# A change to a kernel

A Trainium2 kernel in raw Bass. Each change is traced through the code before it is run; then its result is given, and at the end why.

## The inputs

From the reference program:

~~~python
D_MODEL = 1024
BATCH = 1
SEQ = 1024
DEPTH = 1
DEC_BATCH = 8
DEC_SEQ = 8
PAST_LEN = 4096
PAGE_SIZE = 128
MLA_HEADS = 8
NOPE_DIM = 64
ROPE_DIM = 32
V_DIM = 64
Q_LORA = 384
KV_LORA = 256
MLA_WIDTH = MLA_HEADS * V_DIM
MLA_SCALE = (NOPE_DIM + ROPE_DIM) ** -0.5
ROPE_THETA = 10000.0
Q_BLOCK = 128
CONV_DIM = D_MODEL // 2
CONV_WIDTH = 3
MEM_LEN = 256
X_HEADS = 4
X_HEAD_DIM = 128
X_WIDTH = X_HEADS * X_HEAD_DIM
X_SCALE = X_HEAD_DIM ** -0.5
N_BRANCH = 3
NORM_EPS = 1e-6
DEEPNORM_ALPHA = (2 * DEPTH) ** 0.25
DEEPNORM_BETA = (8 * DEPTH) ** -0.25
NEG_INF = -1e30
SPLIT_SIZES = (Q_LORA, KV_LORA, ROPE_DIM, MLA_WIDTH,
               CONV_DIM, CONV_DIM, CONV_DIM, CONV_DIM,
               X_WIDTH, X_WIDTH, N_BRANCH * D_MODEL)
IN_COLS = int(sum(SPLIT_SIZES))
SPLIT_POINTS = tuple(int(v) for v in np.cumsum(SPLIT_SIZES)[:-1])
kernel_name = "hybrid_mla_shortconv_memxattn_step"
~~~

The reference program's inputs, by name, type and shape:

~~~text
x_prompt: float32 [1, 1024, 1024]
x_sample: float32 [8, 8, 1024]
mem_prompt: float32 [1, 256, 1024]
cache_ckv: float32 [1, 320, 128, 256]
cache_kr: float32 [1, 320, 128, 32]
cache_conv: float32 [1, 8, 2, 512]
cache_mem_k: float32 [1, 8, 256, 4, 128]
cache_mem_v: float32 [1, 8, 256, 4, 128]
page_table: int32 [8, 32]
w_in: float32 [1, 1024, 7328]
q_norm_g: float32 [1, 384]
kv_norm_g: float32 [1, 256]
w_uq: float32 [1, 384, 768]
w_uk: float32 [1, 256, 8, 64]
w_uv: float32 [1, 256, 8, 64]
conv_w: float32 [1, 3, 512]
w_mk: float32 [1, 1024, 512]
w_mv: float32 [1, 1024, 512]
w_p_mla: float32 [1, 512, 1024]
w_p_conv: float32 [1, 512, 1024]
w_p_x: float32 [1, 512, 1024]
w_o: float32 [1, 1024, 1024]
ln_g: float32 [1, 1024]
ln_b: float32 [1, 1024]
~~~

## The kernel

This version passes the check below. Parts that the changes do not touch are left out, as marked.

~~~python
from contextlib import ExitStack
import numpy as np
import concourse.bass as bass
from concourse import mybir
F32 = mybir.dt.float32
F32R = mybir.dt.float32r
I32 = mybir.dt.int32
ALU = mybir.AluOpType
ACT = mybir.ActivationFunctionType
AX = mybir.AxisListType.X
P = 128
BANK = 512
# ... lines 13 to 15 left out
SEQ, DECB, DECS, MEM = 1024, 8, 8, 256
CONV_W = 3
NS = DECB * DECS
T = SEQ + NS
NPT = SEQ // P
NT = NPT + 1
PAST, PAGE = 4096, 128
NPAGES = PAST // PAGE
H, NOPE, ROPE, VD = 8, 64, 32, 64
QK = NOPE + ROPE
HALF = ROPE // 2
QL, KVL = 384, 256
QT, CT = QL // P, KVL // P
MLAW, CONVD, XH, XD = H * VD, D // 2, 4, 128
XW = XH * XD
LAT = QL + KVL + ROPE
# ... lines 32 to 35 left out
NEG = -1e30
# ... lines 37 to 65 left out
def project_latents(nc, ps, a, k, at):
# ... lines 67 to 76 left out
    k["uq"], k["ukv"] = m("p2_uq", [P, QT, H * QK]), m("p2_kv", [P, 2, CT, H * VD])
# ... lines 78 to 86 left out
    assert w_at + 4 * (2 * QT * H * QK + 4 * CT * H * VD) <= w_at + 8 * KT * LAT
    m = Map(nc, w_at)
    k["uqh"], k["uql"] = m("p2_uqh", [P, QT, H * QK], F32R), m("p2_uql", [P, QT, H * QK], F32R)
    k["kvh"], k["kvl"] = m("p2_kvh", [P, 2, CT, H * VD], F32R), m("p2_kvl", [P, 2, CT, H * VD], F32R)
# ... lines 91 to 96 left out
    krt, krs = m("p2_krt", [P, NT, ROPE]), m("p2_krs", [P, NT, ROPE])
    k["kr"] = m("p2_kr", [P, NT, ROPE])
# ... lines 99 to 108 left out
    def t_place(n):
        return (n % (NGR // 2)) // 2, n // (NGR // 2), slice(n % 2 * GW, (n % 2 + 1) * GW)
    w_in = a["w_in"][0]
    with ExitStack() as c:
# ... lines 113 to 118 left out
        blank = f32(wlq[:, KT - 1, 0:BANK])
# ... lines 120 to 130 left out
        def _(sp):
# ... lines 132 to 140 left out
            def t_store(n):
                z, _ = t_set(n)
                kt, pp, cols = t_place(n)
                cols = slice(pp * PW + cols.start, pp * PW + cols.stop)
# ... lines 145 to 147 left out
            def b_store(n):
                blk, part, pp = n // 4, n // 2 % 2, n % 2
                kh, th = ((0, 0), (1, 0), (1, 1))[blk]
                tiles = -((2 * pp + th + 1) * -PW // P)
                sp.wait_ge((xh_done, xl_done)[part], tiles)
                src = (xh, xl)[part][:, kh * KH:(kh + 1) * KH, (2 * pp + th) * PW:(2 * pp + th + 1) * PW]
# ... lines 154 to 202 left out
        def _(pe):
            def turn(i):
# ... lines 205 to 218 left out
            def latents(i, chunks):
                r, b = rows(i), 4 + 2 * (i % 2)
                tok = slice(i * P, i * P + r)
# ... lines 222 to 226 left out
                for t in chunks:
# ... lines 228 to 236 left out
                    for n, (out, x, w) in enumerate(products):
                        on = dict(start=(t == 0 and n == 0), stop=(t == KT - 1 and n == len(products) - 1),
                                  skip_group_check=(i == NT - 1))
# ... lines 240 to 249 left out
            turn(0)
            turn(1)
            latents(0, [0])
            idle_products(1)
            for t in range(KT):
# ... lines 255 to 257 left out
                if t == 3 or t == 5:
                    turn(2 + (t - 3) // 2)
            for i in range(2, NT):
                latents(i, range(KT))
                if i + 2 < NT:
                    turn(i + 2)
# ... lines 264 to 267 left out
            for h in range(XH):
                for n, (t0, tn) in enumerate(PIECES):
# ... lines 270 to 272 left out
                    wc = slice(h * P, (h + 1) * P)
# ... lines 274 to 335 left out
        def _(dve):
# ... lines 337 to 342 left out
            def x_lo(i):
# ... lines 344 to 346 left out
                tok = slice(i * P, i * P + r)
# ... lines 348 to 350 left out
            def make(n):
# ... lines 352 to 356 left out
                elif n < 4:
# ... lines 358 to 424 left out
            for tt, r in ((slice(0, NPT), P), (slice(NPT, NT), NS)):
                dve.tensor_tensor(krt[0:r, tt], raw[0:r, tt], k["cos"][0:r, tt], ALU.mult)
                dve.tensor_tensor(krs[0:r, tt, 0:HALF], raw[0:r, tt, HALF:ROPE], k["sin"][0:r, tt, 0:HALF], ALU.mult)
                dve.tensor_tensor(krs[0:r, tt, HALF:ROPE], raw[0:r, tt, 0:HALF], k["sin"][0:r, tt, HALF:ROPE],
# ... lines 429 to 437 left out
        def _(pool):
            for u in range(NW):
                hi, lo, t = halves(u)
                pool.wait_ge(wh_done, u + 1)
                mine = slice(0, CUT if u < KT else XW)
# ... lines 443 to 449 left out
def key_ends(k, u):
    cols = slice(u // 4 * BANK, (u // 4 + 1) * BANK)
    _, _, kh, kl = k["split"]
    return k["kT"][:, u % 4, cols], kh[0:NOPE, 0, cols], kl[0:NOPE, 0, cols]
def key_bank(u):
    return 7 if u == 7 else 6
def keys_product(pe, ps, k, u):
    tokens = slice(u // 4 * BANK, (u // 4 + 1) * BANK)
    pair = slice(u % 4 * P, (u % 4 + 1) * P)
    for t in range(CT):
        for n, (w, x) in enumerate(((k["kvh"], k["gh"]), (k["kvl"], k["gh"]), (k["kvh"], k["gl"]))):
            last = pe.matmul(ps[:, key_bank(u), :], w[:, 0, t, pair], x[:, t, tokens],
                             start=(t == 0 and n == 0), stop=(t == CT - 1 and n == 2))
    last.then_inc(k["k_done"], 1)
def keep_keys(nc, ps, k, u):
    nc.scalar.wait_ge(k["k_done"], u + 1)
    return nc.scalar.activation(key_ends(k, u)[0], ps[:, key_bank(u), :], ACT.Copy).then_inc(k["k_kept"], 1)
def make_qkv(nc, ps, a, k, at, block):
    uqh, uql, kvh, kvl, kr, tok = k["uqh"], k["uql"], k["kvh"], k["kvl"], k["kr"], k["tok"]
    assert at <= k["qkv_at"] - 4 * (2 * QT * H * QK + 4 * CT * H * VD)
    ch = Map(nc, at)("p2_ch", [P, 2, QT, P], F32R)
    m = Map(nc, k["qkv_low"])
    t1, t2 = m("p2_t1", [P, H, ROPE]), m("p2_t2", [P, H, ROPE])
    cl = m("p2_cl", [P, 2, QT, P], F32R)
    assert m.at <= k["high"]
    gh, gl = k["gh"], Map(nc, k["qkv_at"])("p2_gl", [P, CT, SEQ], F32R)
    k["gl"] = gl
    m = Map(nc, k["qkv_at"] + 2 * 4 * 2 * (QT + CT) * P)
    qh, ql = m("p3_qh", [QK, 2, SEQ], F32R), m("p3_ql", [QK, 2, SEQ], F32R)
    kh, kl = m("p3_kh", [QK, 2, SEQ], F32R), m("p3_kl", [QK, 2, SEQ], F32R)
    k["split"] = qh, ql, kh, kl
    k["split_at"] = k["qkv_at"] + 2 * 4 * 2 * (QT + CT) * P
# ... lines 482 to 484 left out
    with ExitStack() as c:
# ... lines 486 to 489 left out
        q_kept, k_kept, v_kept = sem("q_kept"), sem("k_kept"), sem("v_kept")
        k |= {"k_done": k_done, "k_kept": k_kept, "v_kept": v_kept, "qkv_turned": turned}
# ... lines 492 to 495 left out
        def head_ends(n):
            part = HEAD_PARTS[n]
            cols = slice((part % 2) * BANK, (part % 2 + 1) * BANK)
            bank = (2, 3, 0, 1)[n]
            if part < 2:
                return ps[0:QK, bank, :], [qh[:, 0, cols]], [ql[:, 0, cols]]
            return (ps[0:ROPE, bank, :], [kh[NOPE:QK, s, cols] for s in range(2)],
                    [kl[NOPE:QK, s, cols] for s in range(2)])
# ... lines 504 to 513 left out
        def _(pe):
            def turn(p):
# ... lines 516 to 520 left out
                for t in range(QT + CT):
# ... lines 522 to 524 left out
                if i == NPT:
                    last = pe.transpose(ps[0:ROPE, 2 * s + 1, CT * P:CT * P + r], kr[0:r, i, :], k["ident"][0:r, 0:r])
                last.then_inc(turned, 1)
            def queries(p):
# ... lines 529 to 533 left out
                for half in range(2):
                    cols = slice(half * 4 * QK, (half + 1) * 4 * QK)
                    for t in range(QT):
# ... lines 537 to 542 left out
                        for n, (out, x, w) in enumerate(products):
                            last = pe.matmul(ps[0:out, (4 if p else 6) + half, 0:4 * QK], x, w[:, t, cols],
                                             start=(t == 0 and n == 0), stop=(t == QT - 1 and n == len(products) - 1),
                                             skip_group_check=(p == 0))
                last.then_inc(q_done, 1)
            def values(p):
# ... lines 549 to 552 left out
                tokens = slice((p - 1) * P, p * P)
                for t in range(CT):
                    for n, (x, w) in enumerate(((gh, kvh), (gh, kvl), (gl, kvh))):
                        last = pe.matmul(ps[:, 7, :], x[:, t, tokens], w[:, 1, t, :],
                                         start=(t == 0 and n == 0), stop=(t == CT - 1 and n == 2))
                last.then_inc(v_done, 1)
            def keys(u):
                if u:
                    pe.wait_ge(k_kept, u)
# ... lines 562 to 573 left out
            turn(0)
            for p in range(LAST):
                turn(p + 1)
# ... lines 577 to 591 left out
        def _(act):
            def hi(p):
# ... lines 594 to 599 left out
                c1 = ps[:, 2 * s + 1, 0:CT * P].rearrange("p (t w) -> p t w", w=P)
# ... lines 601 to 603 left out
                else:
                    nc.scalar.activation(k["cnT"][:, :, :], c1[:, :, 0:r], ACT.Copy)
                    last = nc.scalar.activation(k["krT"][:, :], ps[0:ROPE, 2 * s + 1, CT * P:CT * P + r], ACT.Copy)
                last.then_inc(ch_done, 1)
            def keep_q(p):
# ... lines 609 to 611 left out
                if p == 0:
                    for half in range(2):
                        cols = slice(half * 4 * QK, (half + 1) * 4 * QK)
# ... lines 615 to 620 left out
                for half in range(2):
                    cols = slice(half * 4 * QK, (half + 1) * 4 * QK)
# ... lines 623 to 657 left out
        def _(dve):
            def lo(p):
# ... lines 660 to 664 left out
                c1 = ps[:, 2 * s + 1, 0:CT * P].rearrange("p (t w) -> p t w", w=P)
                low = cl[:, s, :, 0:r] if p else ch[:, s, :, NS:2 * NS]
                last = dve.tensor_tensor(low, c0[:, :, 0:r], f32(ch[:, s, :, 0:r]), ALU.subtract)
                if p:
                    tokens = slice((p - 1) * P, p * P)
                    last = dve.tensor_tensor(gl[:, :, tokens], c1, f32(gh[:, :, tokens]), ALU.subtract)
                last.then_inc(cl_done, 1)
            def rope(p):
                i = order[p]
                r = rows(i)
                if p == 0:
                    dve.wait_ge(q_low_kept, 1)
                    for half in range(2):
                        cols = slice(half * 4 * QK, (half + 1) * 4 * QK)
# ... lines 679 to 685 left out
                cos = k["cos"][0:r, i, :].unsqueeze(1).broadcast_to([r, H, ROPE])
                sin = k["sin"][0:r, i, :].unsqueeze(1).broadcast_to([r, H, ROPE])
                dve.tensor_tensor(t1[0:r], qr, cos, ALU.mult)
                dve.tensor_tensor(t2[0:r, :, 0:HALF], qr[:, :, HALF:ROPE], sin[:, :, 0:HALF], ALU.mult)
                dve.tensor_tensor(t2[0:r, :, HALF:ROPE], qr[:, :, 0:HALF], sin[:, :, HALF:ROPE], ALU.mult).then_inc(q_rope, 1)
# ... lines 691 to 715 left out
def prompt_attention(nc, ps, a, k, at, block):
# ... lines 717 to 719 left out
    m = Map(nc, at)
    qh, ql, kh, kl = k["split"]
    PR, PT, LAG = 8, 4, 3
    QB = 2 * P
    pr = m("p3_pr", [P, PR, SEQ])
    pt = m("p3_pt", [P, PT, BANK])
    low = m("p3_low", [VD, 2, QB])
    nmax, tot, rec = m("p3_nmax", [P, PR]), m("p3_tot", [P, PR]), m("p3_rec", [P, PR])
    assert m.at <= k["split_at"]
    blocks = [(h, j) for h in range(H) for j in BLOCKS]
    NB = len(blocks)
    units = [(h, 2 * j + e) for h, j in blocks for e in range(2)]
    NU = len(units)
    n_chunks = lambda n: units[n][1] // 4 + 1
    BANKS = (0, 2, 0, 1, 2, 0, 2, 3)
    bank_of = lambda n: BANKS[n % NPT]
    after = lambda n: n - (2, 2, 2, 3, 3, 2, 2, 3)[n % NPT]
# ... lines 737 to 743 stand in the diff
            return []
        return [[("chunk", g - g % 4 + b, m) for b, m in pair] for pair in PAIRS[g % 4]]
    def chunks(g):
        return [item for pair in pairs(g) for item in pair]
    by_pe = lambda g: [item for item in turns(g) if item[2] < 2]
    ring = []
    for g in range(NB + LAG):
        ring += chunks(g - LAG)[:2] + by_pe(g) + chunks(g - LAG)[2:]
    place = {r: p for p, r in enumerate(ring)}
    chunk_no = {r: c for c, r in enumerate([r for r in ring if r[0] == "chunk"])}
    turn_no = {r: c for c, r in enumerate([r for g in range(NB) for r in turns(g)])}
    block_end = [place[("chunk", g, j)] + 1 for g, (_, j) in enumerate(blocks)]
    def members(item):
        _, g, m = item
        h, j = blocks[g]
        both = [(2 * m, 0), (2 * m, 1), (2 * m + 1, 0), (2 * m + 1, 1)]
        return both if m < j else [both[0], both[1], both[3]]
    with ExitStack() as c:
# ... lines 762 to 768 left out
        k_kept, v_kept = k["k_kept"], k["v_kept"]
        def wait_out(eng, item):
            if item[0] == "turn":
                eng.wait_ge(lo_done, turn_no[item] + 1)
            else:
                eng.wait_ge((pt_act, pt_dve)[chunk_no[item] % 2], chunk_no[item] // 2 + 1)
        def turn_ends(item):
            _, n, part = item
            cols = slice((part % 2) * BANK, (part % 2 + 1) * BANK)
            if part < 2:
                return ps[0:QK, 4 + place[item] % 2, :], qh[:, n % 2, cols], ql[:, n % 2, cols]
            raw = k["kT"][n % 2 * NOPE:(n % 2 + 1) * NOPE, n // 2, cols]
            return raw, kh[0:NOPE, n % 2, cols], kl[0:NOPE, n % 2, cols]
# ... lines 782 to 786 left out
            sp.wait_ge(k["qkv_turned"], NT)
            sp.dma_start(k["mem"][:, :, :], a["mem_prompt"][0].rearrange("(t p) d -> p t d", p=P)).then_inc(mem_in, 16)
            sp.dma_start(k["w_mk"][:, :, :], a["w_mk"][0].rearrange("(t p) n -> p t n", p=P)).then_inc(w_mk_in, 16)
            sp.wait_ge(mem_in, 16)
            sp.wait_ge(w_mk_in, 16)
        @block.tensor
        def _(pe):
            def turn(item):
                _, n, part = item
                p = place[item]
                if p >= 2:
                    wait_out(pe, ring[p - 2])
                for j in range(4):
                    i = (part % 2) * 4 + j
                    src = k["q"][:, i, n * QK:(n + 1) * QK]
                    last = pe.transpose(ps[0:QK, 4 + p % 2, j * P:(j + 1) * P], src, k["ident"][:, :])
                last.then_inc(turned, 1)
# ... lines 804 to 810 stand in the diff
                    last = pe.transpose(ps[:, 4 + p % 2, x * P:(x + 1) * P],
                                        pr[:, (2 * g + e) % PR, kt * P:(kt + 1) * P], k["ident"][:, :])
                last.then_inc(turned, 1)
            def scores(n):
                h, i = units[n]
                s, b = h % 2, bank_of(n)
                if h and n % NPT == 0:
                    pe.wait_ge(lo_done, 4 * h - 1)
                elif h and n % NPT == 2:
                    pe.wait_ge(lo_done, 4 * h)
                if n >= 2:
                    pe.wait_ge(exped, after(n) + 1)
                elif n == 0:
                    pe.wait_ge(k["h_low"], len(HEAD_PARTS))
                    pe.wait_ge(k["first_low"], 2)
                q = slice(i * P, (i + 1) * P)
                for ck in range(i // 4 + 1):
                    k0, kn = ck * BANK, min(BANK, (i + 1) * P - ck * BANK)
                    for j, (x, w) in enumerate(((qh, kh), (qh, kl), (ql, kh))):
                        last = pe.matmul(ps[:, b + ck, 0:kn], x[:, s, q], w[:, s, k0:k0 + kn],
                                         start=(j == 0), stop=(j == 2))
                last.then_inc(scored, 1)
            def values(item):
# ... lines 834 to 837 left out
                if c == 0:
                    pe.wait_ge(k_kept, H)
# ... lines 840 to 842 left out
                on = dict(start=(m == 0), stop=(m == j))
                pe.matmul(ps[0:VD, 6 + g % 2, 0:QB], k["v"][:, 2 * m, h, :], pt[:, c % PT, 0:QB], **on)
                q0 = 0 if m < j else P
                last = pe.matmul(ps[VD:2 * VD, 6 + g % 2, q0:QB], k["v"][:, 2 * m + 1, h, :],
                                 pt[:, c % PT, QB:2 * QB - q0], **on)
                last.then_inc(valued, 1)
            behind = []
            for g in range(NB + LAG):
                if g < NB:
                    scores(2 * g)
                if not pairs(g - LAG):
                    scores(2 * g + 1)
                    for item in by_pe(g):
                        turn(item)
                if g == 0:
                    pe.wait_ge(k_kept, 6)
                    keys_product(pe, ps, k, 6)
# ... lines 860 to 865 stand in the diff
                    if x == 0 and g < NB:
                        scores(2 * g + 1)
                    if x == 0:
                        for item in by_pe(g):
                            turn(item)
                    for item in behind:
                        values(item)
                    behind = pair
            for item in behind:
                values(item)
        @block.scalar
        def _(act):
            def high(item):
                if item[2] < 2:
                    act.wait_ge(turned, place[item] + 1)
                else:
                    act.wait_ge(k_kept, H // 2 + item[1] // 2 + 1)
# ... lines 883 to 908 left out
            for g in range(NB + LAG + 1):
                mine = [item for item in chunks(g - LAG) if chunk_no[item] % 2 == 0]
                if 1 <= g <= NB and g != 2:
# ... lines 912 to 916 left out
                if g < NB:
# ... lines 918 to 927 left out
        def _(dve):
# ... lines 929 to 964 left out
            for g in range(NB + LAG + 1):
                mine = [item for item in chunks(g - LAG) if chunk_no[item] % 2 == 1]
                if 1 <= g <= NB:
                    recip(2 * g - 2)
                if g < NB:
# ... lines 970 to 972 left out
                if 1 <= g <= NB:
                    recip(2 * g - 1)
                if g < NB:
# ... lines 976 to 989 left out
G = NPAGES // 4
NG = DECB * G
S, LAG, AHEAD, NSC, IN_FLIGHT = 4, G, 6, G + 4, 4
# ... lines 993 to 995 left out
def decode_space(nc, k, at):
    e = {}
    m = Map(nc, at)
    e["qlat"], e["qrope"] = m("p5_qlat", [P, CT, DECB, H * DECS]), m("p5_qrope", [P, DECB, H * DECS])
    e["mask"] = m("p5_mask", [H * DECS, DECB, NS])
    e["rows"], e["rot_rows"] = m("p5_rows", [P, NR, 2], I32), m("p5_rot_rows", [P, NR], I32)
    e["row_in"] = m("p5_row_in", [P, 1])
    e["raw_r"] = m("p5_rawr", [P, RAWR, ROTK * ROPE])
    e["raw_r_end"] = m.at
    e["end"] = k["top"] + 4 * QT * H * QK - 4 * ROWK * NAT * KVL
# ... lines 1006 to 1010 left out
    e["q_rows"] = Map(nc, k["q_rows_at"])("p5_q_rows", [P, 2, KVL // 32, H * DECS])
# ... lines 1012 to 1014 left out
    e["kT"], e["rT"] = m("p5_kT", [P, 2 * S, 4, KVL // 32, 32]), m("p5_rT", [P, 2 * S, 4, 32])
    return e
KEYS_EARLY = (7, 11, 15, 19, 23, 27, 32, 32)
def key_slot(n):
    return (n + S) % (2 * S)
def raw_slot(h):
    return (h + NAT - 2) % NAT
def turn_key_group(dve, e, n):
    h, part = n // 2, slice(n % 2 * 4, n % 2 * 4 + 4)
# ... lines 1024 to 1026 left out
def turn_rotary(dve, e, n):
# ... lines 1028 to 1030 left out
    return dve.transpose(e["rT"][:, x:x + 2].rearrange("p x a w -> p (x a w)"),
                         e["raw_r"][:, r % RAWR, half * ROWK * ROPE:(half + 1) * ROWK * ROPE])
# ... lines 1033 to 1050 left out
def cross_prompt(nc, ps, a, k, at, e, clear_old, block):
# ... lines 1052 to 1054 left out
    wuk, qlat, qrope = k["ukv"][:, 0], e["qlat"], e["qrope"]
# ... lines 1056 to 1059 left out
    pr, pt = m("p4_pr", [P, PR, MEM]), m("p4_pt", [P, 2, MT, BANK])
    wukT, qsT = m("p5_wukT", [NOPE, H, KVL]), m("p5_qsT", [NOPE, H, NS])
# ... lines 1062 to 1066 left out
    assert m.at <= TOP - 4 * 2 * CT * H * VD
# ... lines 1068 to 1071 left out
    with ExitStack() as c:
# ... lines 1073 to 1085 left out
        e["prompt_y"], e["prompt_out"], e["prompt_units"] = y_kept, o_done, NU // 4
        @block.sync
        def _(sp):
# ... lines 1089 to 1096 left out
            for t in range(CT):
                for z in range(4):
                    sp.dma_start(k["q_kept"][:, :, 4 * t + z, :].rearrange("b r w -> r b w"),
                                 qlat[32 * z:32 * (z + 1), t, :, :]).then_inc(q_stored, 16)
            sp.wait_ge(q_stored, 16 * 4 * CT)
# ... lines 1102 to 1109 left out
        def _(pe):
# ... lines 1111 to 1129 left out
            for h in range(H):
# ... lines 1131 to 1133 left out
            for t in range(CT):
                for j in range(H // 2):
# ... lines 1136 to 1141 left out
            for t in range(CT):
# ... lines 1143 to 1157 left out
            def scores(n):
                i, h = units[n]
                if n >= 3:
                    pe.wait_ge(exped, n - 2)
                pe.matmul(ps[:, n % 3, 0:MEM], k["qx"][:, h, i * P:(i + 1) * P], kT[:, h, :],
                          start=True, stop=True).then_inc(scored, 1)
# ... lines 1164 to 1183 left out
            for n in range(NU + 6):
                if n < NU:
                    scores(n)
# ... lines 1187 to 1191 left out
        def _(act):
# ... lines 1193 to 1225 left out
            def keep_y(f):
                i, h = units[4 * f]
                act.wait_ge(o_done, f + 1)
                nc.scalar.activation(k["y_x"][:, h, i * P:i * P + BANK], ps[:, 5 + f % 2, :], ACT.Copy).then_inc(y_kept, 1)
# ... lines 1230 to 1237 left out
        def _(dve):
            by_seq = lambda x: x.rearrange("p b (h w) -> p h b w", w=DECS)
            def mem_low(z):
                dve.wait_ge(mh_done, z + 1)
                cols = slice(2 * z, 2 * z + 2)
# ... lines 1243 to 1254 left out
            for j in range(4):
                last = dve.tensor_copy(by_seq(qrope[j * ROPE:(j + 1) * ROPE]),
                                       q[NOPE:QK].rearrange("p h (b w) -> p h b w", w=DECS))
            last.then_inc(q_kept, 1)
            dve.wait_ge(uk_turned, 1)
            for z in range(2):
                for t in range(CT):
# ... lines 1262 to 1275 left out
            for t in range(CT):
                last = dve.tensor_copy(by_seq(qlat[:, t]),
                                       ps[:, LAT_BANK[t], :].rearrange("p (h b w) -> p h b w", b=DECB, w=DECS))
# ... lines 1279 to 1335 left out
def late_space(nc, k, e, at, dec_at):
# ... lines 1337 to 1342 left out
    assert m.at <= at + 4 * (2 * NT * ROPE + CT * NS + NS + KVL) == dec_at
# ... lines 1344 to 1362 left out
def decode_attention(nc, ps, a, k, at, e, late, clear_old, block):
    R = H * DECS
    HK = BANK // 2
    NB = KVL // 32
    raw_c, raw_r, raw_in, raw_r_in = e["raw_c"], e["raw_r"], e["raw_in"], e["raw_r_in"]
    qlat, qrope, mask, wuv = e["qlat"], e["qrope"], e["mask"], k["ukv"][:, 1]
    q_rows, q_in = e["q_rows"], e["q_in"]
    kT, rT = e["kT"], e["rT"]
    m = Map(nc, at + 8 * S * P * (NB + 1))
# ... lines 1372 to 1374 left out
    ptn = m("p5_ptn", [NS, 2, R])
    gmax, nmax, mh = m("p5_gmax", [P, DECB, G + 2]), m("p5_nmax", [P, 2]), m("p5_mh", [P, 2])
    tots, tot, rec = m("p5_tots", [P, 2, G + 1]), m("p5_tot", [P, 2]), m("p5_rec", [P, 2])
    tlow, tsum = m("p5_tlow", [R, 2]), m("p5_tsum", [R, 2])
    on, pair_id = m("p5_on", [P, KVL]), m("p5_pair_id", [P, R])
    oT = m("p5_oT", [P, CT, H, NS])
    SIDE = 4
    def bank_at(n):
        return 4 if n // S == 1 else 0
    def probs_at(p):
        return 5 + p // 2 % 2, pt[:, p // 2 % 2]
    def acc(b):
        return 0 if b == DECB - 1 else 7
    assert m.at <= k["kv_at"]
    with ExitStack() as c:
        sem = lambda n: k["sem"]("p5_" + n)
        keys_done, scored, s_done = e["keys_done"], sem("scored"), sem("s_done")
        side_turned, side_kept, cleared = sem("side_turned"), sem("side_kept"), sem("cleared")
        upper, shifted, low_max, maxed, exped = (sem("upper"), sem("shifted"), sem("low_max"), sem("maxed"),
                                                 sem("exped"))
        tot_done, tot_shift, tot_sum, rec_low, recd = (sem("tot_done"), sem("tot_shift"), sem("tot_sum"),
                                                       sem("rec_low"), sem("recd"))
        p_turned, pt_done, pv_done = sem("p_turned"), sem("pt_done"), sem("pv_done")
        o_normed, o_turned, o_placed = sem("o_normed"), sem("o_turned"), sem("o_placed")
        rest_kept = sem("rest_kept")
        y_done, q6_clear = sem("y_done"), sem("q6_clear")
        prompt_y, prompt_out = e["prompt_y"], e["prompt_out"]
        new_scored, new_kept, new_maxed = sem("new_scored"), sem("new_kept"), sem("new_maxed")
        new = ps[0:R, bank_at(S), S * 64:S * 64 + NS]
        def own_keys(x):
            step = NS + DECS
            flat = x.rearrange("p b w -> p (b w)")
            body = flat[:, 0:(DECB - 1) * step].rearrange("p (b w) -> p b w", w=step)
            return body[:, :, 0:DECS], flat[:, (DECB - 1) * step:]
        @block.sync
        def _(sp):
            for b in range(2, DECB):
                sp.wait_ge(scored, (b - 1) * G // S)
                load_queries(sp, k, e, b)
                if b >= DECB - KV_EARLY:
                    x = b - (DECB - KV_EARLY)
                    sp.wait_ge(keys_done, NH - 9 + 3 * x)
                    load_mem(sp, a, late["kv"][:, x], x, k["kv_early"][x])
            mid = list(range(KV_EARLY, KV_EARLY + KV_MID))
            for blk, part in X_EARLY:
                if mid and late["x_free"](blk, part) >= NG - LAG:
                    sp.wait_ge(scored, NG // S)
                    for b in mid:
# ... lines 1423 to 1427 left out
        def _(pe):
            def turn_side(j):
# ... lines 1430 to 1434 left out
                last = pe.transpose(ps[0:NS, SIDE, 0:R], sn[:, j, :], k["ident"][0:R, 0:R])
# ... lines 1436 to 1440 left out
            def turn_out(b):
                pe.wait_ge(o_normed, b + 1)
                for t in range(CT):
                    last = pe.matmul(ps[:, SIDE, (1 + t) * R:(2 + t) * R], on[:, t * P:(t + 1) * P], pair_id[:, :],
                                     start=True, stop=True)
                return last
            def scores(n, part):
                b = n // G
                x = key_slot(n)
                cols = lambda i, f: ps[f * R:(f + 1) * R, bank_at(n) + i, 0:S * 64].rearrange("p (x w a) -> p x a w", x=S, a=2)
                if 0 in part:
                    pe.wait_ge(q_in[b % 2], 64 * (b // 2 + 1))
                    if n == S:
                        pe.wait_ge(rest_kept, 1)
                    else:
                        pe.wait_ge(s_done, S if n == 2 * S else n)
                    pe.wait_ge(keys_done, n // 2 + 2)
                for d in part:
                    for f in range(2):
                        for i in range(4):
                            rows = slice(32 * i, 32 * (i + 1))
                            last = pe.matmul(cols(i, f), q_rows[rows, b % 2, d, :],
                                             kT[rows, x:x + S, 2 * f:2 * f + 2, d, :], start=(d == 0), stop=False,
                                             tile_position=(32 * i, f * R))
                if NB - 1 not in part:
                    return
                for f in range(2):
                    for i in range(4):
                        rows = slice(32 * i, 32 * (i + 1))
# ... lines 1470 to 1484 stand in the diff
                    pe.wait_ge(pt_done, p // 2 - 1)
                for w in range(4):
                    last = pe.transpose(ps[:, probs_at(p)[0], w * P:(w + 1) * P],
                                        sc[:, (p + w // 2) % NSC, w % 2:HK:2],
                                        k["ident"][:, :])
                last.then_inc(p_turned, 1)
            def values(n):
                b, g = n // G, n % G
                pe.wait_ge(pt_done, n // 2 + 1)
                to, held = acc(b), probs_at(n - n % 2)[1]
                if g == 0:
                    pe.wait_ge(side_kept, b + 1)
                    if 0 < b < DECB - 1:
                        pe.wait_ge(o_normed, b)
                for f in range(2):
                    for e in range(2):
                        last = pe.matmul(ps[e * R:(e + 1) * R, to, 0:KVL], held[:, n % 2, f, e * R:(e + 1) * R],
                                         raw_c[:, raw_slot(n // 2), 4 * (n % 2) + 2 * e + f, :], start=(g == 0 and f == 0),
                                         stop=(g == G - 1 and f == 1))
                    if g == 0 and f == 0:
                        for z in range(2):
                            own = slice(z * KVL // 2, (z + 1) * KVL // 2)
                            pe.matmul(ps[z * R:(z + 1) * R, to, own], ptn[:, b % 2, :], k["cn"][:, own], start=False,
                                      stop=False, tile_position=(0, z * R))
                last.then_inc(pv_done, 1)
            def pair(p):
                values(p)
                values(p + 1)
# ... lines 1513 to 1528 stand in the diff
                elif p > 0 and p % G == 0:
                    scores(n, range(NB // 2))
                    turn_side(p // G)
                    turn_probs(p)
                    scores(n, range(NB // 2, NB))
                else:
                    scores(n, range(NB))
                if p >= 0:
                    turn_probs(p + 2)
                    pair(p)
                    if p % G == 0:
                        turn_probs(p + 4)
                    pair(p + 2)
            turn_side(DECB - 1)
            turn_probs(NG - G)
            for p in range(NG - G, NG, 2):
                if p + 2 < NG:
# ... lines 1546 to 1553 left out
            for h in range(H):
                for t in range(CT):
                    last = pe.matmul(ps[0:VD, 7, h * NS:(h + 1) * NS], wuv[:, t, h * VD:(h + 1) * VD], oT[:, t, h, :],
                                     start=(t == 0), stop=(t == CT - 1))
            last.then_inc(y_done, 1)
        def out_cols(b):
            src = ps[:, SIDE, R:(1 + CT) * R].rearrange("p (t h w) -> p t h w", h=H, w=DECS)
            return [(oT[:, t, :, b * DECS:(b + 1) * DECS], src[:, t]) for t in range(CT)]
        @block.scalar
        def _(act):
            def side(j):
                act.wait_ge(side_turned, j + 1)
                last = nc.scalar.activation(ptn[:, j % 2, :], ps[0:NS, SIDE, 0:R], ACT.Copy)
# ... lines 1567 to 1577 left out
            def exps(b, g):
# ... lines 1579 to 1581 left out
                r = R if g < 0 else P
# ... lines 1583 to 1591 left out
            act.wait_ge(prompt_out, e["prompt_units"])
            nc.scalar.activation(k["y_x"][:, h, i * P:i * P + BANK], ps[:, bank, :],
                                 ACT.Copy).then_inc(rest_kept, 1)
# ... lines 1595 to 1612 left out
        def _(dve):
            def keys(n):
                if n >= 2 * S:
                    dve.wait_ge(scored, (n - 2 * S) // S + 1)
# ... lines 1617 to 1619 left out
            def keys_at(n):
                if n <= S:
                    return ((2 * S, 2 * S + 2), (3 * S,))[n // S]
                return [x for x in (n + AHEAD, n + AHEAD + 2) if x < NG]
            def new_keys():
                dve.wait_ge(new_scored, 1)
                own = new.rearrange("p (b w) -> p b w", w=DECS)
                body, last = own_keys(sn)
                dve.tensor_tensor(body, own[:, 0:DECB - 1, :], body, ALU.add)
                dve.tensor_tensor(last, own[:, DECB - 1, :], last, ALU.add).then_inc(new_kept, 1)
                dve.wait_ge(new_kept, 1)
                dve.tensor_reduce(gmax[0:R, 0:DECB - 1, G], body, AX, ALU.max)
                dve.tensor_reduce(gmax[0:R, DECB - 1, G:G + 1], last, AX, ALU.max).then_inc(new_maxed, 1)
            def keep_scores(n):
                b, g = n // G, n % G
                dve.wait_ge(scored, n // S + 1)
# ... lines 1636 to 1638 left out
                src = ps[:, bank_at(n):bank_at(n) + 4, n % S * 64:(n % S + 1) * 64]
                dve.tensor_tensor_reduce(by_row(sc[:, n % NSC, :]), src, by_row(zero[:, :]), 1.0, -3e38, ALU.add, ALU.max,
                                         gmax[:, b, g:g + 1]).then_inc(s_done, 1)
                if g == G - 1:
# ... lines 1643 to 1648 left out
                    dve.tensor_reduce(mh[R:P, s:s + 1], gmax[R:P, b, 0:G], AX, ALU.max).then_inc(upper, 1)
# ... lines 1650 to 1652 left out
                    dve.tensor_copy(gmax[0:R, b, G + 1:G + 2], mh[R:P, s:s + 1]).then_inc(shifted, 1)
# ... lines 1654 to 1656 left out
                    elif b >= 2:
                        dve.wait_ge(exped, (b - 1) * (G + 1))
                    dve.tensor_reduce(nmax[0:R, s:s + 1], gmax[0:R, b, :], AX, ALU.max, negate=True).then_inc(low_max, 1)
                    dve.wait_ge(low_max, b + 1)
                    dve.tensor_copy(nmax[R:P, s:s + 1], nmax[0:R, s:s + 1]).then_inc(maxed, 1)
# ... lines 1662 to 1666 left out
            def total(b):
# ... lines 1668 to 1675 left out
                dve.tensor_copy(one(tlow, 0, R), one(tot, R, P)).then_inc(tot_shift, 1)
                dve.wait_ge(tot_shift, b + 1)
                dve.tensor_tensor(one(tsum, 0, R), one(tot, 0, R), one(tlow, 0, R), ALU.add).then_inc(tot_sum, 1)
                dve.wait_ge(tot_sum, b + 1)
                dve.reciprocal(one(rec, 0, R), one(tsum, 0, R)).then_inc(rec_low, 1)
                dve.wait_ge(rec_low, b + 1)
                dve.tensor_copy(one(rec, R, P), one(rec, 0, R)).then_inc(recd, 1)
            def side(j):
                dve.wait_ge(side_turned, j + 1)
                dve.tensor_copy(ptn[:, j % 2, :], ps[0:NS, SIDE, 0:R]).then_inc(side_kept, 1)
# ... lines 1686 to 1694 left out
            dve.wait_ge(prompt_out, e["prompt_units"])
            dve.wait_ge(k["stored"][1], 32)
            dve.memset(zero[:, :], 0.0)
            dve.tensor_copy(pair_id[0:R, :], k["ident"][0:R, 0:R])
            dve.tensor_copy(pair_id[R:P, :], k["ident"][R:P, R:P])
            dve.memset(tots[:, :, :], 0.0).then_inc(cleared, 1)
            dve.wait_ge(cleared, 1)
            for n in range(0, NG, S):
                p = n - LAG
                if p >= 0 and p % G == S:
                    total(p // G)
                early_keys = keys_at(n)[:1] if n > S else []
                for x in early_keys:
                    keys(x)
                for x in range(n, n + S):
# ... lines 1710 to 1727 left out
            for h in range(XH):
                dve.tensor_copy(q6[:, :, h, 0:DECS], k["qx_s"][:, h, :].rearrange("p (b s) -> p b s", s=DECS))
        @block.gpsimd
        def _(pool):
# ... lines 1732 to 1735 left out
            for n in range(0, NG, S):
                pool.wait_ge(scored, n // S + 1)
                fetch(n // 2 + 5)
                if n // S + RAWR + 1 < NR:
                    gather_rotary(nc, a, e, n // S + RAWR + 1)
# ... lines 1741 to 1759 left out
def merge_space(nc, k, at, late):
# ... lines 1761 to 1776 left out
    e["pd"] = [m(f"p7_pd{z}", [P, DECB, 2 + DECS]) for z in range(2)]
# ... lines 1778 to 1821 left out
def w_sum(dve, e, g, i):
# ... lines 1823 to 1830 left out
    elif i == S2:
# ... lines 1832 to 1835 left out
    elif i == S3:
# ... lines 1837 to 1853 left out
def cross_decode(nc, ps, a, k, at, e, block):
# ... lines 1855 to 1860 left out
    R = P // XH
# ... lines 1862 to 1875 left out
    with ExitStack() as c:
# ... lines 1877 to 1905 left out
        def _(pe):
            def turn(b):
# ... lines 1908 to 1916 left out
            def scores(b):
                pe.wait_ge(kt_low, b + 1)
                pe.wait_ge(kt_high, b + 1)
                if b:
                    pe.wait_ge(exped, b)
                for h in range(XH):
                    last = pe.matmul(ps[h * R:(h + 1) * R, 4, 0:MEM], q[:, b, h, :], kT[:, b % 2, h, :], start=True,
                                     stop=True, tile_position=(0, h * R))
                last.then_inc(scored, 1)
# ... lines 1926 to 1932 left out
            def values(b):
# ... lines 1934 to 1936 left out
                for j in range(MT):
                    for h in range(XH):
                        last = pe.matmul(ps[h * R:(h + 1) * R, 6, 0:XD], pt[:, b % 2, j, h * R:(h + 1) * R],
                                         kv(b)[:, 1, j, h * XD:(h + 1) * XD], start=(j == 0), stop=(j == MT - 1),
                                         tile_position=(0, h * R))
# ... lines 1942 to 1956 left out
            for r in range(DECB + 3):
                in_step(((r, turn), (r - 1, scores), (r - 2, turn_probs), (r - 3, values), (r - 4, turn_out)))
# ... lines 1959 to 1994 left out
        def _(dve):
# ... lines 1996 to 2019 left out
            def keep_y(b):
                dve.wait_ge(o_turned, b + 1)
                src = ps[:, 7, 0:P].rearrange("p (h w) -> p h w", w=R)
                dve.tensor_copy(k["y_x"][:, :, SEQ + b * DECS:SEQ + (b + 1) * DECS], src[:, :, 0:DECS]).then_inc(y_kept, 1)
# ... lines 2024 to 2038 left out
def merge(nc, ps, a, k, e, block):
# ... lines 2040 to 2054 left out
    ring = slabs("p7_ring", ring_at, [P, T])
# ... lines 2056 to 2067 left out
    g_two, b_two = t("p8_g_two", [P, BANK]), t("p8_b_two", [P, BANK])
# ... lines 2069 to 2071 left out
    two = [(slice(half * NS, (half + 1) * NS), slice(half * BANK, (half + 1) * BANK)) for half in range(2)]
# ... lines 2073 to 2083 left out
    STARTS = (A11, S1, A12)
    def banks(g, chain):
        lo = (2 * (g % 2), 4, 6)[chain]
        return slice(lo, lo + 2)
# ... lines 2088 to 2099 left out
    with ExitStack() as c:
# ... lines 2101 to 2125 left out
        def wait_slot(eng, g, o, second=0):
# ... lines 2127 to 2130 left out
            elif s < RST:
# ... lines 2132 to 2149 left out
        def _(sp):
# ... lines 2151 to 2162 left out
            def load_gate(p):
# ... lines 2164 to 2168 left out
                if bi < 2:
# ... lines 2170 to 2173 left out
                    sp.dma_start(ring[p % 4][:, :], k["g_kept"][BRANCHES[bi], d]).then_inc(ring_in[p % 4], 16)
# ... lines 2175 to 2228 left out
            for part, half in two:
                sp.dma_start(g_two[part, :], a["ln_g"][:, half].broadcast_to([NS, BANK])).then_inc(ln_in, 16)
                sp.dma_start(b_two[part, :], a["ln_b"][:, half].broadcast_to([NS, BANK])).then_inc(ln_in, 16)
            def r_dma(i):
                if i >= 2:
                    sp.wait_ge(h_done, i - 1)
                if i == NT - 1:
                    for part, half in two:
                        sp.dma_start(xr[part, i % 2, 0:BANK], x_src(i, "x_prompt", "x_sample")[:, half]
# ... lines 2238 to 2256 left out
            for part, half in two:
                sp.dma_start(x_src(NT - 1, "y_p", "y_s")[:, half], hb[part, (NT - 1) % 2, 0:BANK]
# ... lines 2259 to 2263 left out
        def _(pe):
            def product(g, i):
                q = NPROD * g + i
                if g == 0:
                    if i == A11:
                        pe.wait_ge(cross_conv, 1)
                    elif i == A12:
# ... lines 2271 to 2277 left out
                elif i == S1 and g:
                    pe.wait_ge(added[2], g)
                elif i == S2:
                    pe.wait_ge(kept[0], g + 1)
                elif i == A12 and g:
                    pe.wait_ge(added[0], g)
                elif i == S3:
                    pe.wait_ge(kept[2], g + 1)
                elif i == S4:
                    pe.wait_ge(kept[1], g + 1)
                elif i == A22:
# ... lines 2289 to 2293 left out
                for z in range(2):
                    for t in range(KH):
                        for n, (part, v) in enumerate(((0, xh), (0, xl), (1, xh))):
                            last = pe.matmul(ps[:, lo + z, 0:PW], w[:, q % NW, part, t, :], v[:, t, z * PW:(z + 1) * PW],
                                             start=(i in STARTS and t == 0 and n == 0), stop=(t == KH - 1 and n == 2),
                                             skip_group_check=(i not in STARTS))
# ... lines 2300 to 2305 left out
            for p in range(NJ):
# ... lines 2307 to 2310 left out
                for n, (t0, tn) in enumerate(PIECES):
# ... lines 2312 to 2315 left out
                    elif g == 4:
                        pe.wait_ge(added[2], NGRP)
                    elif g == 6:
                        pe.wait_ge(added[1], NGRP)
                        pe.wait_ge(c21_kept, NGRP)
                    elif g >= 8:
# ... lines 2322 to 2331 left out
            for i in range(NT):
# ... lines 2333 to 2335 left out
                elif i == 1:
# ... lines 2337 to 2351 left out
                for t in range(KT):
# ... lines 2353 to 2357 left out
                    mine = slice(i * P, i * P + r)
                    for q, (v, o) in enumerate(((mh[:, t, mine], oh), (mh[:, t, mine], ol), (ml[t][:, mine], oh))):
                        for half in range(2):
                            last = pe.matmul(ps[0:r, 2 * (i % 2) + half, :], v, o[t][:, half * BANK:(half + 1) * BANK],
# ... lines 2362 to 2364 left out
        def _(act):
# ... lines 2366 to 2385 left out
            def u_high(bi, j):
                if bi == 0:
                    act.wait_ge(prod_done, NQ1 - NPROD + S1 + 1)
                elif bi == 1:
# ... lines 2390 to 2404 left out
            for g in range(NGRP):
                for i in range(NPROD):
# ... lines 2407 to 2410 left out
                    elif i > 3:
# ... lines 2412 to 2445 left out
        def _(dve):
# ... lines 2447 to 2454 left out
            def finish(g, o):
# ... lines 2456 to 2475 left out
                elif kind == "b":
# ... lines 2477 to 2479 left out
                else:
# ... lines 2481 to 2485 left out
                    else:
# ... lines 2487 to 2489 left out
                        by_seq = lambda ap: ap.rearrange("p (b s) -> p b s", s=DECS)
                        last = dve.tensor_tensor(pd[tile][:, :, 2:2 + DECS], by_seq(v[:, 1, pn:PW]), by_seq(y[:, SEQ:T]),
                                                 ALU.mult)
                    last.then_inc(used, 1)
            def convolve(g, tile):
# ... lines 2495 to 2500 left out
                y_d = y[:, SEQ:T].rearrange("p (b s) -> p b s", s=DECS)
                for n in range(CONV_W):
                    tap = cw[:, n, j:j + 1]
                    for src, dst in ((x_p[:, n:n + SEQ], y[:, 0:SEQ]), (x_d[:, :, n:n + DECS], y_d)):
# ... lines 2505 to 2512 left out
                dve.tensor_copy(st[:, j, 2:2 + 2 * DECB].rearrange("p (b k) -> p b k", k=2), x_d[:, :, DECS:DECS + 2]
# ... lines 2514 to 2579 left out
            for p in range(NJ):
                bi, d = divmod(p, KT)
                for n, (t0, tn) in enumerate(PIECES):
# ... lines 2583 to 2588 left out
                    else:
                        dve.wait_ge(ring_in[p % 4], 16 * (p // 4 + 1))
                        gate = ring[p % 4][:, t0:t0 + tn]
# ... lines 2592 to 2626 left out
            for i in range(NT):
# ... lines 2628 to 2630 left out
                width, g_w, b_w = (BANK, g_two, b_two) if last_tile else (D, g_b, b_b)
# ... lines 2632 to 2636 left out
                src = ps[0:r, 2 * s:2 * s + width // BANK, :].rearrange("p b w -> p (b w)")
# ... lines 2638 to 2640 left out
                for half in range(width // BANK):
                    last = dve.bn_stats(stats[0:r, s, half, :], h[:, half * BANK:(half + 1) * BANK])
# ... lines 2643 to 2659 left out
def hybrid_step(nc, a):
    with ExitStack() as c:
        ps = c.enter_context(nc.psum_tensor("ps", [P, 8, BANK], F32))
# ... lines 2663 to 2678 left out
        k["q_kept"] = nc.dram_tensor("q_kept", [DECB, 32, KVL // 32, H * DECS], F32).ap()
        small = keep.at
        k |= {"ssq": keep("ssq", [P, NT, 2]), "q_s": keep("q_s", [NS, H * QK]), "qx_s": keep("qx_s", [P, XH, NS])}
# ... lines 2682 to 2684 left out
        k["y_x"], k["y_mla"] = keep("y_x", [P, XH, T]), keep("y_mla", [P, H // 2, T])
# ... lines 2686 to 2688 left out
        k["top"] = TOP - 4 * (QT * H * QK + 2 * CT * H * VD)
        attn = Map(nc, keep.at)
        k["cos"], k["sin"] = attn("cos", [P, NT, ROPE]), attn("sin", [P, NT, ROPE])
        k["cnT"], k["krT"], k["cn"] = attn("cnT", [P, CT, NS]), attn("krT", [ROPE, NS]), attn("cn", [NS, KVL])
# ... lines 2693 to 2698 left out
        k["q"] = attn("q", [P, NPT, H * QK])
        k["kT"] = attn("kT", [P, H // 2, SEQ])
        k["gh"] = attn("gh", [P, CT, SEQ], F32R)
        k["v"] = attn("v", [P, NPT, H, VD])
# ... lines 2703 to 2710 left out
        before = len(sems)
# ... lines 2712 to 2721 left out
def tables():
    pos = np.zeros((NT, P), np.float32)
    pos[:NPT] = np.arange(SEQ, dtype=np.float32).reshape(NPT, P)
    pos[NPT, :NS] = np.tile(PAST + np.arange(DECS, dtype=np.float32), DECB)
    freq = np.float32(10000.0) ** (-np.arange(HALF, dtype=np.float32) * np.float32(2.0 / ROPE))
# ... lines 2727 to 2732 left out
    new = np.full((H, DECS, DECB, DECB, DECS), NEG)
    for b in range(DECB):
        for s in range(DECS):
            new[:, s, b, b, :s + 1] = 0.0
    new = new.reshape(H * DECS, DECB, NS)
    row_in = (np.arange(P) % RPP)[:, None]
    return {"ident": np.eye(P), "cos": cos, "sin": sin, "causal": causal, "new_mask": new,
# ... lines 2740 to 2743 left out
_OUTS = [("y_p", (1, SEQ, D)), ("y_s", (DECB, DECS, D)), ("new_ckv_p", (1, 1, SEQ, KVL)),
         ("new_kr_p", (1, 1, SEQ, ROPE)), ("new_conv_p", (1, 1, 2, CONVD)), ("new_mem_k", (1, 1, MEM, XH, XD)),
         ("new_mem_v", (1, 1, MEM, XH, XD)), ("new_ckv_s", (1, DECB, DECS, KVL)),
         ("new_kr_s", (1, DECB, DECS, ROPE)), ("new_conv_s", (1, DECB, 2, CONVD))]
# ... lines 2748 to 2761 left out
~~~

## The check

Each version is built for the chip and then run in the instruction-level simulator with its race detector on. The run must end, and the outputs must be finite and agree with the reference within bounds. A version can fail by a data race, a semaphore race, a deadlock, NaN or inf, wrong values, a read of memory that it has not written, or a refusal by the build. The simulator fills memory that was never written with NaN and refuses most reads of bytes that still belong to an earlier tile. The race detector takes semaphore waits and drains, with what follows from them, as order. Queue order serves between TensorE's matmuls and transposes, except in the row-tile case below; on another engine it does not order a compute instruction's write after an earlier compute instruction's read, whatever the distance. It also counts as data races, when nothing orders them, two engines on one PSUM bank and 32-partition quadrant, reads included; two matmuls from different row tiles of one tiling mode into one bank and quadrant; and two Pool instructions in which different Q7 cores both read or both write the same 16 partitions, the cores being counted from each operand's start partition. A wait on an engine's compute instruction covers its earlier compute instructions. Most reads of SBUF or PSUM bytes last written under another tensor's name are refused, padding included.

## Change 1, to the kernel above

~~~diff
--- before.py
+++ after.py
@@ -737,7 +737,8 @@
     assert all(n_chunks(n) == 1 for n in range(NU) if n % NPT in (2, 3, 6, 7))
     def turns(g):
         h = g // 4 + 1
-        return [("turn", h, part) for part in ((1,), (2, 3), (0,), ())[g % 4]] if g < NB and h < H else []
+        parts = ((1,), (2, 3), (0,), ()) if g >= 4 else ((), (), (1, 2), (3, 0))
+        return [("turn", h, part) for part in parts[g % 4]] if g < NB and h < H else []
     PAIRS = [[((0, 0), (0, 1)), ((0, 2), (0, 3))], [((1, 0), (2, 0))], [((2, 1), (2, 2))], [((3, 0), (3, 1))]]
     def pairs(g):
         if not 0 <= g < NB:
@@ -804,7 +805,8 @@
             def turn_probs(item):
                 _, g, m = item
                 p = place[item]
-                wait_out(pe, ring[p - 2])
+                if p >= 2:
+                    wait_out(pe, ring[p - 2])
                 if m == 0:
                     pe.wait_ge(normed, 2 * g + 2)
                 for x, (kt, e) in enumerate(members(item)):
@@ -860,6 +862,10 @@
                 elif g == 1:
                     pe.wait_ge(v_kept, NPT)
                     keys_product(pe, ps, k, 7)
+                elif g == 2:
+                    pe.wait_ge(k_kept, 7)
+                    for _ in range(4):
+                        pe.matmul(ps[:, 6, :], kl[:, 0, 0:P], kh[:, 0, 0:BANK], start=True, stop=True)
                 for x, pair in enumerate(pairs(g - LAG)):
                     for item in pair:
                         turn_probs(item)
@@ -1470,15 +1476,15 @@
                         last = pe.matmul(cols(i, f), qrope[rows, b, :], rT[rows, x:x + S, 2 * f:2 * f + 2, :],
                                          start=False, stop=True, tile_position=(32 * i, f * R))
                 last.then_inc(scored, 1)
-            def new_scores(part):
-                for b in range(DECB):
-                    own = slice(b * DECS, (b + 1) * DECS)
-                    ql, key = ((qlat[:, part, b, :], k["cnT"][:, part, own]) if part < CT else
-                               (qrope[0:ROPE, b, :], k["krT"][:, own]))
-                    last = pe.matmul(new[:, own], ql, key, start=(part == 0 and b == 0), stop=(part == CT),
-                                     skip_group_check=True)
-                if part == CT:
-                    last.then_inc(new_scored, 1)
+            def new_scores():
+                for part in range(CT + 1):
+                    for b in range(DECB):
+                        own = slice(b * DECS, (b + 1) * DECS)
+                        ql, key = ((qlat[:, part, b, :], k["cnT"][:, part, own]) if part < CT else
+                                   (qrope[0:ROPE, b, :], k["krT"][:, own]))
+                        last = pe.matmul(new[:, own], ql, key, start=(part == 0 and b == 0), stop=(part == CT),
+                                         skip_group_check=True)
+                last.then_inc(new_scored, 1)
             def turn_probs(p):
                 pe.wait_ge(exped, p // G * (G + 1) + 3 + p % G)
                 if p >= 4:
@@ -1513,16 +1519,10 @@
             for n in range(0, NG, S):
                 p = n - LAG
                 if n == S:
-                    new_scores(CT)
-                if n == 0:
-                    scores(n, range(3))
                     pe.wait_ge(prompt_y, e["prompt_units"] - 1)
                     pe.wait_ge(rest_kept, 1)
-                    new_scores(0)
-                    scores(n, range(3, 6))
-                    new_scores(1)
-                    scores(n, range(6, NB))
-                elif p == 0:
+                    new_scores()
+                if p == 0:
                     scores(n, range(NB))
                     turn_side(0)
                     turn_probs(0)
~~~

### Trace

1. The diff, in order.
 - `turns(g)`: for g = 0..3 (head 1) the parts become (), (), (1, 2), (3, 0); from g = 4 they are as before. Touches `ring`, `place`, `turn_no`, `block_end`, banks 4 and 5, `turned`, `lo_done`.
 - `turn_probs` of `prompt_attention`: the wait applies only when `p >= 2`.
 - `g == 2` in the PE loop: wait `k_kept` 7, then four matmuls into bank 6 from `kl` and `kh`, slot 0.
 - `new_scores` of `decode_attention`: all parts in one call, with one increment of `new_scored`.
 - Decode PE loop: scores(0) is no longer split; the waits on `prompt_y` and `rest_kept` and all of `new_scores` move to n == S. Bank 4, columns 256:320.

2. Ring by hand. The PAIRS table gives four chunks of block 0 at g = 3. g = 0 and 1 add nothing; g = 2 adds turn(1,1) at place 0. g = 3 adds chunk(0,0) and chunk(0,1) at 1 and 2, turn(1,0) at 3, chunk(0,2) and chunk(0,3) at 4 and 5. The PE at g = 2 has no pairs, so it runs scores(4), scores(5), turn(1,1). At g = 3 it runs scores(6), two probability turns, then at `x == 0` scores(7) and turn(1,0), then the second pair. Issue order equals ring order, so `turned` reaches place + 1 correctly. Later trips repeat the old pattern with places counted from the same list. Two turns by the PE and all chunks remain, so nothing is dropped.

3. Does place 1 index the ring backwards? chunk(0,0) now has p = 1, and `ring[p - 2]` would be the last item of the ring. The new `if p >= 2` skips it. Place 1 is the first use of bank 5 in this ring; in the old ring place 1 was turn(1,0), also without a wait, one g earlier. Every PE turn here follows scores(0), which waits `h_low` 4 and `first_low` 2, and the bank is used later than before. The guard closes the index question.

4. Are head 1's operands ready for scores(8)? The order of `turn_no` is parts 1, 2, 3, 0, the same as before. scores(8) waits `lo_done` 4h-1 = 3: query part 1 and both key parts. scores(10) waits `lo_done` 4: part 0. Parts 2 and 3 read `k["kT"][64:128, 0, cols]`; `high` waits `k_kept` 4 + 0 + 1 = 5, which covers u = 0 and u = 4, the two token halves of that pair. Closed.

5. Waits at g = 3. Place 2 waits turn(1,1): `lo_done` 1. Place 3 waits chunk 0: `pt_act` 1. Place 4 waits chunk 1: `pt_dve` 1. Place 5 waits turn(1,0): `lo_done` 4. Could this close a cycle? Chunk numbers 0 and 2 belong to ScalarE, 1 and 3 to VectorE. Before, no g had both four chunks and a PE turn; now g = 3 has. If VectorE handled chunk 3 (place 5) before lo(1,0), place 5 would never start. If it handles its first chunk, then the turns, then the rest, there is no cycle. The bodies of both loops, after their `mine` lists, are left out. The printed ring formula `chunks(g - LAG)[:2] + by_pe(g) + chunks(g - LAG)[2:]` does cover such a g. The printed lines show no cycle, and the order stays a risk.

6. The remaining dependence of the probability turns at g = 3: m == 0 waits `normed` 2 for block 0, whose scores 0 and 1 were issued at g = 0. The chunk numbering does not change, because `chunk_no` filters out turns, so the parity of `pt_act` and `pt_dve` and the `pt[:, c % PT]` slots stay. `block_end` is derived from `place`. Closed.

7. The four added matmuls. `kl[:, 0, 0:P]` is 96 partitions by 128 columns, `kh[:, 0, 0:BANK]` is 96 by 512, both F32R in SBUF; the output is 128 by 512 fp32, one bank. This is legal. Were the bytes written under those names? scores(0) already reads `kh` slot 0 under its waits, and head 0's scores read all of `kl` slot 0 for columns 0:128; both are covered by `first_low` 2 and `h_low` 4. Closed by those waits.

8. Is bank 6 free? `keys_product(pe, ps, k, 6)` wrote it at g = 0, and ScalarE's `keep_keys` increments `k_kept` on the read itself; k_kept 7 counts u = 0..6. The wait therefore orders the read before the write. Bank 7 is untouched. The next writer of bank 6 is values of block 0 on the PE with `start=(m == 0)`. The Trainium skill's PSUM page says PSUM writes of matmuls land in issue order and that a `first_mm` matmul clears the written quadrants' bits over the bank; the two halves start at partitions 0 and 64 and cover all four quadrants. The last values block that leaves columns unwritten reads none of the dummy data: a later `on` matmul for j == 0 starts with columns P:QB only in the upper half, and the lower half's keys alone serve columns 0:P.

9. Correction to step 8 for the j == 0 case: g % 4 == 1 is that block, so it uses bank 7, since 6 + g % 2 = 7. The dummy data lies in bank 6, and block 0 has j = 3, whose first product is full width. The dummy data is fully replaced in columns 0:256.

10. Can the wait for `k_kept` 7 hang? It comes after scores(5) and turn(1,1), so everything of g <= 2 is issued already. ScalarE would have to place keep_keys(6) after work of g = 3. Its place is left out; the product was ready at g = 0. Head 2's later overwrite of slot 0 must follow scores(7), issued after the dummies on the same queue, so a wait on those scores covers them; that wait's line is left out.

11. Decode, n = 0: p = -8, so `p == 0` and `p > 0` fail and `else` runs `scores(0, range(NB))`. It waits `q_in`, `s_done` 0 and `keys_done` 2. Banks 0..3 were already written by d = 0..2 before the removed waits, so those waits did not guard these banks. Closed.

12. Does `scored` 1 now promise too little? It no longer implies `rest_kept`. VectorE waits `prompt_out` itself before touching its buffers. Pool's fetch after `scored` 1 is still ordered after every earlier PE read. ScalarE's outstanding work is PSUM into `y_x`, in the `keep` map, apart from the raw pages. SP first waits `scored` 2, which follows the moved waits.

13. n = 4: waits `prompt_y`, `rest_kept`, then 24 products into bank 4, partitions 0:64. The first has start and clears the bank's bits there; the other seven of part 0 overwrite, and parts 1 and 2 add. No other start falls between. scores(4) follows in columns 0:256; its start clears bits, not data. The K = 32 part uses row tile 0, and scores in bank 4 use i = 0, the same row tile. `new_scored` is still raised once, directly before scores(4), exactly where the old part CT raised it. Do `cnT` and `qlat` survive? The late loads printed sit behind `scored` 2 or more, after these reads.

14. Weighing. No fault follows from the printed lines. The riskiest new access is the dummy write to bank 6, closed by `pe.wait_ge(k_kept, 7)`. The open risk is a deadlock at g = 3 if VectorE copies chunk 3 before lo(1,0), in lines left out. The forecast is a pass.

Verdict before the run: it passes the check (chance of passing: 73 in 100).

### Result

The version passed the check. It also gave the right result on a Trainium2 chip.

## Why change 1 passed

A near version deadlocked:

~~~text
DeadlockException: Deadlock detected!
simulate(): machine quiescent with 33 timeline(s) still parked — deadlock:
  core 0 I-2221: parked on SemWait { wait: SyncWait { sync_type: semaphore, id: 176, ant_name: Some("p3_pt_dve"), wait_mode: sem_ge_imm, wait_value: Some(40), wait_reg: None }, receive_overhead_ns: 12 }
  core 0 I-3306: parked on SemWait { wait: SyncWait { sync_type: semaphore, id: 172, ant_name: Some("p3_turned"), wait_mode: sem_ge_imm, wait_value: Some(2), wait_reg: None }, receive_overhead_ns: 8 }
[cut]
~~~

From that version to this one (the hunks that bear on the fault; 3 others are left out):

~~~diff
--- before.py
+++ after.py
@@ -806,5 +806,6 @@
                 _, g, m = item
                 p = place[item]
-                wait_out(pe, ring[p - 2])
+                if p >= 2:
+                    wait_out(pe, ring[p - 2])
                 if m == 0:
                     pe.wait_ge(normed, 2 * g + 2)
~~~

The new `turns` leaves only turn(1,1) ahead of block 0, so chunk(0,0) stands at place 1. In the kernel before the change, turn(1,1) and turn(1,0) held places 0 and 1. chunk(0,0) stood at place 2, so the unguarded `wait_out(pe, ring[p - 2])` named `ring[0]`.

At place 1, `ring[p - 2]` is `ring[-1]`, by Python indexing the last item of the ring. Each head has 4 + 2 + 2 + 2 = 10 chunks, so eight heads have 80. The last has number 79, which is odd, so the wait is on `pt_dve` for 79 // 2 + 1 = 40. That is the wait on which I-2221 is parked (`p3_pt_dve`, 40), likely the PE. I-3306 is parked on `p3_turned` 2, place + 1 for place 1; this is likely ScalarE's copy of chunk 0. The first chunk waited for the last, which can only come after it.

`if p >= 2:` removes that wait. Nothing in this ring used bank 5 before place 1, so no wait is owed to an earlier ring item. The rule comes from the code, and the message confirms the count. The near version differs elsewhere too, but its 40 and 2 are fully explained by the unguarded index.

The trace in hindsight. The forecast was right. Step 3 decided it: it found that `ring[p - 2]` would be the last item and closed that with `if p >= 2`. Step 14 ranks the bank 6 write as the riskiest access, while the near run shows that the guard carried the most risk.

Steps 5 and 10 rested on left-out lines, and step 4 on a left-out order of the copies. The pass settles both doubts for the simulator: no cycle at g = 3 between chunk 3 and lo(1,0), and `k_kept` 7 is reached at g = 2. The near run, parked at place 1 of g = 3, had likely passed the `k_kept` wait already. The chip's right result agrees.

To carry over. When a change moves items in a list that code indexes with `p - 2`, recompute the place of the first item of each kind, and check that none below 2 reaches an unguarded lookup, since a negative index silently names the end of the list.
